# A change to a kernel

A Trainium2 kernel in raw Bass. Each change is traced through the code before it is run; then its result is given, and at the end why.

## The inputs

From the reference program:

~~~python
D_MODEL = 1024
BATCH = 1
SEQ = 512
DEPTH = 2
N_META = 16
BLOCK = 128
WINDOW = 128
RET_HEADS = 8
RET_QK_DIM = D_MODEL // 16
RET_V_DIM = D_MODEL // 8
ATT_Q_HEADS = 8
ATT_KV_HEADS = 2
ATT_GROUP = ATT_Q_HEADS // ATT_KV_HEADS
ATT_HEAD_DIM = D_MODEL // 16
ROPE_DIM = ATT_HEAD_DIM // 4
ROPE_THETA = 500000.0
XPOS_THETA = 10000.0
D_FF = 4 * D_MODEL
EPS = 1e-6
NEG_INF = -1e30
RET_QK = RET_HEADS * RET_QK_DIM
RET_V = RET_HEADS * RET_V_DIM
ATT_Q = ATT_Q_HEADS * ATT_HEAD_DIM
ATT_KV = ATT_KV_HEADS * ATT_HEAD_DIM
SPLITS = (RET_QK, RET_QK, RET_V, RET_V, ATT_Q, ATT_KV, ATT_KV, D_MODEL, D_MODEL)
D_IN = sum(SPLITS)
DEPTH_2 = 1
CHUNK = 64
MEM_LEN = 256
CONV_W = 4
GDN_HEADS = 4
GDN_DK = 128
GDN_DV = 128
GDN_QK = GDN_HEADS * GDN_DK
GDN_VD = GDN_HEADS * GDN_DV
LRU_DIM = D_MODEL // 2
LRU_BLOCKS = 8
LRU_BW = LRU_DIM // LRU_BLOCKS
LRU_C = 8.0
MIX_DIM = GDN_VD + LRU_DIM
IN_SPLITS = (3 * GDN_QK, GDN_VD, GDN_HEADS, GDN_HEADS, LRU_DIM, LRU_DIM)
XA_HEADS = 4
def setup_inputs(seed=0):
    out = dict(first_inputs(seed))
    for name, value in second_inputs(seed + 1).items():
        if name != "x":
            out[name + "_2"] = value
    return out
def setup_inputs(seed=0):
    import zlib
    import numpy as np
    out = dict(_drawn_inputs(seed))
    spreads = {}
    factors = {'attn_sink': 8.0,
     'gdn_norm_w_2': 5.519,
     'lru_conv_b_2': 5.298,
     'lru_ba_2': 8.0,
     'lru_bx_2': 8.0,
     'norm_xattn_w_2': 8.0,
     'norm_mem_w_2': 8.0,
     'norm_ffn_w_2': 10.461}
    for name, (base, spread) in spreads.items():
        noise = np.random.default_rng([zlib.crc32(name.encode()), seed]).standard_normal(out[name].shape)
        drawn = base * np.exp(spread * noise) if base else spread * noise
        out[name] = __import__('jax').numpy.asarray(drawn.astype(out[name].dtype))
    for name, factor in factors.items():
        out[name] = (out[name] * factor).astype(out[name].dtype)
    return out
~~~

## The kernel

This version passes the check below. Parts that the changes do not touch are left out, as marked.

~~~python
import concourse.bass as bass
from concourse import mybir
from contextlib import ExitStack
D, TT, NM = 1024, 528, 16
C_OFF, N = {}, 0
for _n, _w in [("ident", 128), ("ones", 128), ("onesm", 128), ("eps", 1), ("iota", 128), ("permR", 128), ("permA", 128),
               ("cosR", 528), ("sinR", 528), ("cosA", 528), ("sinA", 528), ("rel", 928),
               ("mA", 416), ("mB", 272), ("mC", 144), ("sel", 4)]:
    C_OFF[_n] = (N, _w)
    N += _w
C_W = N
C_S = 513
# ... lines 13 to 20 left out
JT = [(0, 16)] + [(16 + 128 * j, 128) for j in range(4)]
# ... lines 22 to 24 left out
        self.name, self.sem, self.n, self.known, self.seen = name, sem, 0, known, seen
    def tick(self, *event):
        self.n += 1
        if event:
            self.mark(*event)
        return 1
    def mark(self, *event):
        self.seen[self.name, event] = self.n
    def at(self, *event):
        return self.known.get((self.name, event), 1)
# ... lines 35 to 40 left out
    def take(self, *event):
        self.i = (self.i + 1) % len(self.slots)
        slot = self.slots[self.i]
        back = self.back(slot[2])
        slot[2] = event
        slot[3] += 1
        self.seen[self.name, event] = (slot[0], slot[1], slot[3])
        return slot[0], back
    def of(self, *event):
        return self.known.get((self.name, event), self.slots[0])[0]
# ... lines 51 to 54 left out
    def give(self, q, *event):
        self.seen.setdefault((self.name, "back", event), []).append((q.name, q.n))
# ... lines 57 to 61 left out
def program(nc, A, out, known, seen):
    F, U32, FR = mybir.dt.float32, mybir.dt.uint32, mybir.dt.float32r
    ALU, ACT, AX = mybir.AluOpType, mybir.ActivationFunctionType, mybir.AxisListType
    MUL, ADD, SUB, MAX, MIN = ALU.mult, ALU.add, ALU.subtract, ALU.max, ALU.min
    ctx = ExitStack()
    with ctx:
        MH = ctx.enter_context(nc.sbuf_tensor("MH", [128, MHW], F))
        PSM = ctx.enter_context(nc.psum_tensor("PSM", [128, 8, 512], F))
# ... lines 70 to 74 left out
        with nc.sbuf_tensor("CN", [128, C_W - C_S], F) as CN:
            with (nc.sbuf_tensor("QK", [128, 24 * TT], F) as QK,
                  nc.sbuf_tensor("WK", [128, 11696], F) as WK):
                pass
            with (nc.sbuf_tensor("SG", [128, 16 * TT], F) as SG,
# ... lines 80 to 82 left out
                  nc.sbuf_tensor("OA", [128, 8 * TT], FR) as OA):
                pass
            with (nc.sbuf_tensor("HD", [128, 16 * TT], FR) as HD,
                  nc.sbuf_tensor("FY", [128, 8 * TT], F) as FY,
                  nc.sbuf_tensor("FT", [128, 7 * TT], F) as FT):
                pass
        with (nc.sbuf_tensor("AB", [128, 128], FR) as AB,
              nc.sbuf_tensor("M", [128, STAGE - 128], F) as M):
            pass
        with nc.sbuf_tensor("LOW", [128, ME_OFF], F):
            with nc.sbuf_tensor("ME", [128, 4096], FR) as ME:
                pass
        with (nc.sbuf_tensor("AC", [128, 3 * 1024], FR) as AC,
              nc.sbuf_tensor("MQ", [128, STAGE - 3072], F) as MQ):
            pass
        with nc.sbuf_tensor("CH", [128, 3 * 1024], F) as CH:
# ... lines 99 to 101 left out
        def sem(name):
            return ctx.enter_context(nc.semaphore(name))
        T, V, S, G = (Progress(n, sem(n), known, seen) for n in ("pe_done", "dve_done", "act_done", "pool_done"))
# ... lines 105 to 122 left out
        at = [0]
# ... lines 124 to 130 left out
        oVec = oS_ + C_S
# ... lines 132 to 134 left out
        con = {n: MH[:, oS_ + o:oS_ + o + w] if o < C_S else CN[:, o - C_S:o - C_S + w] for n, (o, w) in C_OFF.items()}
# ... lines 136 to 142 left out
        ps = ring("ps", [0, 2, 4, 6])
        def pv(b, n, rows=128):
            return PSM[0:rows, b:b + 2, 0:264] if n == TT else PSM[0:rows, b, 0:n]
        def fv(ap, n):
            return ap.rearrange("p (a b) -> p a b", a=2) if n == TT else ap
        def segs(n):
            return [(0, 0, 264), (1, 264, 528)] if n == TT else [(0, 0, n)]
        def gemm(e, b, lhs, rhs, n, rows=128):
            for s, lo, hi in segs(n):
                for k in range(len(lhs)):
                    m = e.matmul(PSM[0:rows, b + s, 0:hi - lo], lhs[k], rhs[k][:, lo:hi],
                                 start=(k == 0), stop=(k == len(lhs) - 1))
            return m
        def part(e, b, lhs, rhs, n, k, of):
            for s, lo, hi in segs(n):
                m = e.matmul(PSM[:, b + s, 0:hi - lo], lhs, rhs[:, lo:hi],
                             start=(k == 0), stop=(k == of - 1), skip_group_check=True)
            return m
        order, first = [], {}
# ... lines 162 to 186 left out
        class Halves:
# ... lines 188 to 202 left out
            def act(self, e, k):
                for i in range(self.made.get("act", 0), min(k + 1, len(order))):
                    p, back = self.parts.take(i)
                    e.wait_ge(self.loaded[i % 3], 16 * (i // 3 + 1))
                    for q, v in back:
                        e.wait_ge(q.sem, v)
                    e.activation(p[:, 0:1024], self.raw.of(i), ACT.Copy).then_inc(S.sem, S.tick("w", i))
                    self.made["act"] = i + 1
            def dve(self, e, k):
                for i in range(self.made.get("dve", 0), min(k + 1, len(order))):
                    self.made["dve"] = i + 1
                    if i in self.pooled:
                        continue
                    p = self.parts.of(i)
                    e.wait_ge(S.sem, S.at("w", i))
                    e.tensor_tensor(p[:, 1024:2048], self.raw.of(i), p[:, 0:1024].bitcast(F), SUB).then_inc(
                        V.sem, V.tick("w", i))
                    self.raw.give(V, i)
# ... lines 221 to 226 left out
            def both(self, i, cols=128):
                p, k = self.parts.of(i), 1024 // cols
                return ([p[:, cols * j:cols * j + cols] for j in range(k)],
                        [p[:, 1024 + cols * j:1024 + cols * j + cols] for j in range(k)])
        W = Halves()
        def tile_pe(e, event, i, ws, xs, n, rows=128, ready=None, last=True):
            b, back = ps.take(*event)
            for q, v in back:
                e.wait_ge(q.sem, v)
            e.wait_ge(W.rest(i).sem, W.rest(i).at("w", i))
            (wh, wl), (xh_, xl_) = ws, xs
            kk = len(wh)
            for k in range(kk):
                if ready:
                    ready(k)
                for s_, lo, hi in segs(n):
                    dst = PSM[0:rows, b + s_, 0:hi - lo]
                    e.matmul(dst, wh[k], xh_[k][:, lo:hi], start=(k == 0), stop=False, skip_group_check=True)
                    e.matmul(dst, wh[k], xl_[k][:, lo:hi], start=False, stop=False, skip_group_check=True)
                    m = e.matmul(dst, wl[k], xh_[k][:, lo:hi], start=False, stop=(k == kk - 1), skip_group_check=True)
            m.then_inc(T.sem, T.tick(*event))
            if last:
                W.parts.give(T, i)
        def us(lo=0, n=TT):
            return [u[:, lo:lo + n] for u in uh], [u[:, lo:lo + n] for u in ul]
# ... lines 252 to 256 left out
        def halves_dve(e, tag, src, w, rs, tmps, n, between=lambda k: None):
# ... lines 258 to 271 left out
        def norm_act(e, tag, tiles, n, rs, sqs, scale, ready, count=8):
# ... lines 273 to 275 left out
                    e.wait_ge(T.sem, T.at("ss", tag, k - len(sqs)))
                e.activation(sqs[k % len(sqs)][:, 0:n], tiles[k], ACT.Square).then_inc(S.sem, S.tick("sq", tag, k))
            rstd_act(e, tag, n, rs, scale, "ss", count - 1)
        def rstd_act(e, tag, n, rs, scale, *done):
            e.preload_act_table(ACT.Ln)
            e.wait_ge(T.sem, T.at(done[0], tag, *done[1:]))
            e.activation(fv(rs[:, 0:n], n), pv(ps.of("ss", tag), n), ACT.Ln, bias=eps, scale=scale).then_inc(S.sem, S.tick())
            ps.give(S, "ss", tag)
            e.wait_ge(S.sem, S.n)
            e.activation(rs[:, 0:n], rs[:, 0:n], ACT.Exp, scale=-0.5).then_inc(S.sem, S.tick("rstd", tag))
# ... lines 286 to 296 left out
                                       op1=MUL).then_inc(V.sem, V.tick("scaled", tag, k))
        def cut(n):
            return [(0, 264), (264, 528)] if n == TT else [(0, n // 2), (n // 2, n)]
        def bank(b, n, h):
            lo, hi = cut(n)[h]
            return PSM[:, b + h, 0:hi - lo] if n == TT else PSM[:, b, lo:hi]
        class Sums:
# ... lines 304 to 308 left out
            def square(self, e, h, k, src):
# ... lines 310 to 312 left out
                e.activation(self.buf(h, k), src, ACT.Square).then_inc(S.sem, S.tick("sq", self.tag, h, k))
            def add(self, e, h, k):
                if k:
# ... lines 316 to 319 left out
                    e.tensor_tensor(a, a, self.buf(h, k), ADD).then_inc(G.sem, G.tick("acc", self.tag, h, k))
            def total(self, e, h, b):
                e.wait_ge(G.sem, G.at("acc", self.tag, h, 7))
                lo, hi = self.cut[h]
                e.matmul(PSM[:, b, 0:hi - lo], con["ones"], self.buf(h, 0), start=True, stop=True,
                         skip_group_check=True).then_inc(T.sem, T.tick("total", self.tag, h))
        def pieces(o):
            return PIECES.get(o, [])
        at[0] = 0
        oQR, oKR, oV, oQA, oKA, oVA = (place(4 * TT), place(4 * TT), place(5 * 1024), place(4 * TT), place(TT + 16),
                                       place(640))
        qr = [QK[:, oQR + k * TT:oQR + k * TT + TT] for k in range(4)]
        kr = [QK[:, oKR + k * TT:oKR + k * TT + TT] for k in range(4)]
# ... lines 333 to 335 left out
        vR = QK[:, oV:oV + 5120].rearrange("p (j n) -> p j n", j=5)
        vA = QK[:, oVA:oVA + 640].rearrange("p (j n) -> p j n", j=5)
        wt = lambda i: WK[:, i * TT:i * TT + TT]
        sq3, rsX = [wt(i) for i in range(3)], wt(3)
        means = [(WK[:, 3 * TT + 16 * t:3 * TT + 16 * t + 2], WK[:, 3 * TT + 16 * t + 2:3 * TT + 16 * t + 10]) for t in range(4)]
# ... lines 341 to 349 stand in the diff
        pt_b = lambda i, half: PT[:, (2 * i + half) * 256:(2 * i + half) * 256 + 256]
        pt_m = lambda half: WK[0:16, oX + 2448 + 256 * half:oX + 2704 + 256 * half]
        tiny = [WK[:, oX + 2960 + i * 8:oX + 2960 + i * 8 + (8 if i < 3 else 16)] for i in range(4)]
        oah = [OA[:, k * TT:k * TT + TT] for k in range(4)]
        oal = [OA[:, (4 + k) * TT:(4 + k) * TT + TT] for k in range(4)]
        qm = WK[:, oX + 3008:oX + 3072]
# ... lines 356 to 359 left out
            return PSM[:, b, 0:64 if n < 0 else 512].rearrange("p (a q) -> p a q", a=4)
        goh = [GOH[:, k * TT:k * TT + TT] for k in range(8)]
        gol = [GOL[:, k * TT:k * TT + TT] for k in range(8)]
# ... lines 363 to 369 stand in the diff
        def toks():
            return [(128, [13], lambda j, nj: vA[0:nj, j, :])] + [
                (256, [14 + 2 * c, 15 + 2 * c], lambda j, nj, c=c: vR[0:nj, j, 256 * c:256 * c + 256]) for c in range(4)]
        def in_pe(e, l):
            if l == 0:
                b, back = ps.take("ss", ("pre", l))
                e.wait_ge(con_in, 32)
                e.wait_ge(V.sem, V.at("acc", ("pre", l), 7))
                gemm(e, b, [con["ones"]], [sq3[0]], TT).then_inc(T.sem, T.tick("ss", ("pre", l), 7))
# ... lines 379 to 381 left out
            def perm(r):
                dst, kind, lo = rots(l)[r]
# ... lines 384 to 390 left out
                gemm(e, b, [con["perm" + kind]], [rx[r % 3][:, 0:m]], m).then_inc(T.sem, T.tick("perm", l, r))
            def tok(t):
                n, cs, _ = toks()[t]
# ... lines 394 to 414 left out
        def in_act(e, l):
            i0 = first["in", l]
            if l == 0:
                for k in range(8):
# ... lines 419 to 421 left out
                    e.activation(ut[(k - 1) % 3] if k else sq3[0], hT[k], ACT.Square).then_inc(S.sem, S.tick("sq", ("pre", l), k))
# ... lines 423 to 426 left out
                e.activation(all_, all_, ACT.Exp).then_inc(S.sem, S.tick("lg"))
# ... lines 428 to 431 left out
            def tok(t):
                n, cs, dst = toks()[t]
                W.act(e, i0 + cs[-1] + 2)
                for j, (j0, nj) in enumerate(JT):
                    if j % 2:
                        e.wait_ge(T.sem, T.at("tok", l, t, j))
                        e.activation(dst(j, nj), PSM[0:nj, ps.of("tok", l, t, j), 0:n],
                                     ACT.Copy).then_inc(S.sem, S.tick("tok", l, t, j))
                        ps.give(S, "tok", l, t, j)
            for r, (dst, kind, lo) in enumerate(rots(l)):
# ... lines 442 to 445 left out
                    e.wait_ge(G.sem, G.at("cos", l, r - 3))
                    e.wait_ge(T.sem, T.at("perm", l, r - 3))
                e.activation(fv(rx[r % 3][:, 0:m], m), pv(ps.of("rot", l, r), m), ACT.Copy).then_inc(S.sem, S.tick("x", l, r))
# ... lines 449 to 456 stand in the diff
            if l == 0:
                for k in range(1, 8):
                    e.wait_ge(S.sem, S.at("sq", ("pre", l), k))
                    if k > 1:
                        e.wait_ge(V.sem, V.n)
                    e.tensor_tensor(sq3[0], sq3[0], ut[(k - 1) % 3], ADD).then_inc(V.sem, V.tick("acc", ("pre", l), k))
# ... lines 463 to 465 left out
            def sin(r):
                dst, kind, lo = rots(l)[r]
# ... lines 468 to 475 left out
                e.tensor_tensor(dst[:, lo:], dst[:, lo:], y[:, 0:m], ADD).then_inc(V.sem, V.tick("rot", l, r))
            def tok(t):
                n, cs, dst = toks()[t]
                W.dve(e, i0 + cs[-1] + 2)
                for j, (j0, nj) in enumerate(JT):
                    if j % 2 == 0:
                        e.wait_ge(T.sem, T.at("tok", l, t, j))
                        e.tensor_copy(dst(j, nj), PSM[0:nj, ps.of("tok", l, t, j), 0:n]).then_inc(
# ... lines 484 to 489 left out
            if l == 0:
                e.wait_ge(S.sem, S.at("lg"))
                for i in (0, 2):
                    ap = MH[:, oVec + 80 + 8 * i:oVec + 88 + 8 * i]
                    e.tensor_scalar(ap, ap, -1.0, None, MUL).then_inc(V.sem, V.tick())
            for t in range(1, 5):
# ... lines 496 to 503 stand in the diff
            e.wait_ge(S.sem, S.at("tok", l, t, 3))
            for (r, j0, j1), m in zip(((16, 0, 1), (128, 1, 5)), means[t - 1]):
                x = vR[0:r, j0:j1, c:c + 256].rearrange("p j (a n) -> p j a n", a=2)
                y = m[0:r].rearrange("p (j a) -> p j a", a=2)
                e.wait_ge(V.sem, V.n)
                e.tensor_reduce(y, x, AX.X, ADD).then_inc(V.sem, V.tick())
                e.wait_ge(V.sem, V.n)
# ... lines 511 to 528 stand in the diff
            else:
                e.wait_ge(cn_in, 32)
            for r, (dst, kind, lo) in enumerate(rots(l)):
                e.wait_ge(S.sem, S.at("x", l, r))
                e.tensor_tensor(dst[:, lo:], rx[r % 3][:, 0:TT - lo], con["cos" + kind][:, lo:],
                                MUL).then_inc(G.sem, G.tick("cos", l, r))
            stage_end(G, ("in", l))
# ... lines 536 to 637 stand in the diff
            after_all(e, ("in", l))
# ... lines 639 to 645 stand in the diff
        def shape(n):
            if n < 0:
                return 0, 64, [(0, 144)], con["mC"], [1], 0, 16
            q0 = 16 + 128 * n
            if n == 0:
                return q0, 128, [(0, 272)], con["mB"], [1, 2], 0, 16
            if n == 1:
                return q0, 128, [(0, 400)], con["mA"][:, 0:400], [1, 2, 3], 0, 16
            if n == 2:
                return q0, 128, [(144, 544)], con["mA"][:, 16:416], [2, 3, 4], 384, 0
# ... lines 656 to 658 left out
        def queries(n, a, half):
            p0 = 64 * half
# ... lines 661 to 667 left out
        def turned_out(l, s, half):
            n, a = steps(l)[s]
            nq, nb, bank = shape(n)[1], len(shape(n)[4]), ps.of("at", l, s) + half
# ... lines 671 to 674 left out
        def att_pe(e, l):
# ... lines 676 to 678 left out
            def scores(s):
                n, a = st_[s]
                q0, nq, ks, mask, blk, om, ob = shape(n)
                b, back = ps.take("as", l, s)
                for q, v in back:
                    e.wait_ge(q.sem, v)
                if n in (-1, 2):
                    e.wait_ge(G.sem, G.at("meta queries" if n < 0 else "meta keys", l))
                o = 0
                for lo, hi in ks:
                    for half in range(2):
                        m = e.matmul(PSM[0:nq, b + half, o:o + hi - lo], queries(n, a, half),
                                     kx[64 * half:64 * half + 64, lo:hi], start=True, stop=True, skip_group_check=True)
                    o += hi - lo
                m.then_inc(T.sem, T.tick("as", l, s))
# ... lines 694 to 706 left out
                m.then_inc(T.sem, T.tick("at", l, s))
            def values(s):
# ... lines 709 to 711 left out
                if n < 0 or a == 1:
                    _, back = heads_out.take("ao", l, n)
# ... lines 714 to 738 left out
        def att_pool(e, l):
# ... lines 740 to 747 left out
            for s, (n, a) in enumerate(steps(l)):
                o, nq = keys(n), shape(n)[1]
                if s >= 3:
                    e.wait_ge(T.sem, T.at("at", l, s - 3))
                src = sink[:, :, a]
                if n < 0:
                    e.wait_ge(V.sem, V.at("sinks"))
                    src = tiny[3][:, 8:10]
# ... lines 756 to 799 left out
                    e.wait_ge(T.sem, T.at("at", l, s - 2))
# ... lines 801 to 819 left out
                    e.wait_ge(T.sem, T.at("gate", l, f))
                    e.activation(fv(sg[f][:, 0:n], n), pv(ps.of("gate", l, f), n), ACT.Copy).then_inc(
                        S.sem, S.tick("gate", l, f))
# ... lines 823 to 832 left out
                    e.wait_ge(T.sem, T.at("at", l, s - 2))
# ... lines 834 to 840 left out
        def fill_pe(e, l, f):
            c0 = 16 * l
            i = first["fill", l] + 8 + f
            tile_pe(e, ("gate", l, f), i, W.both(i), us(c0, TT - c0), TT - c0)
        def mix_pe(e, l):
            c0 = 16 * l
# ... lines 847 to 970 left out
            def scaled(h, k):
                lo, hi = cut(n)[h]
                e.wait_ge(S.sem, S.at("rstd", ("post", l), h))
                e.scalar_tensor_tensor(out=mo[k][:, lo:hi], in0=mo[k][:, lo:hi], scalar=vec(4 * l + 1, k),
                                       in1=tm[5][:, lo:hi], op0=MUL, op1=MUL).then_inc(V.sem, V.tick())
                e.wait_ge(V.sem, V.n)
                x = hT[k][:, c0 + lo:c0 + hi]
                e.tensor_tensor(x, x, mo[k][:, lo:hi], ADD).then_inc(V.sem, V.tick("h1", l, h, k))
# ... lines 979 to 1033 left out
                e.wait_ge(T.sem, T.at("gate", l, f))
# ... lines 1035 to 1099 left out
        def ff_pe(e, l):
            c0 = 16 * l
# ... lines 1102 to 1134 left out
        def ff_act(e, l):
            c0 = 16 * l
# ... lines 1137 to 1182 left out
        def ff_dve(e, l):
            c0 = 16 * l
# ... lines 1185 to 1208 left out
            def down(g):
                for d in range(8):
                    if d % 2 == 0:
                        W.dve(e, first["down", l, g] + d // 2 + 2)
                    y, src = fv(fy[d][:, 0:n], n), pv(ps.of("down", l, g, d), n)
# ... lines 1214 to 1232 left out
        at[0] = 128
        oq, ok, ov, oz, oxr, ogt = (place(2048) for _ in range(6))
        okt, ovt, owt, ost, oT = place(2048), place(2048), place(2048), place(512), place(10 * 512)
        at[0] = STAGE - 2048 - 416 - C2_W
# ... lines 1237 to 1241 left out
        q_, k_, v_, z_, xr, gt, ktm, vtm, atn, nwT = (four(o) for o in (oq, ok, ov, oz, oxr, ogt, okt, ovt, oat, owt))
# ... lines 1243 to 1262 left out
        osq_ = UF[:, 4 * TT:4 * TT + 1024]
        ors_ = UF[:, 6 * TT:6 * TT + 1024]
        Kx = [sb(ok + i * 256, 256) for i in range(8)]
# ... lines 1266 to 1272 stand in the diff
        def conv_of(o):
            return (xr[o], 88 + 4 * o, 104 + o) if o < 4 else ((q_ + k_ + v_)[o - 4], 40 + 4 * (o - 4), None)
        def add_dve(e, tag):
            for o in range(8):
                W.dve(e, first[tag] + o + 3)
                e.wait_ge(T.sem, T.at(tag, o))
                e.tensor_tensor(xT[o], PSM[:, ps.of(tag, o), 0:T2], xT[o], ADD).then_inc(V.sem, V.tick(tag, o))
                ps.give(V, tag, o)
        def mxp_pe(e):
# ... lines 1282 to 1286 left out
            def lru(i):
# ... lines 1288 to 1292 left out
                for n in range(2):
                    gemm(e, b + n, [sb(owl + 512 * n + 128 * i, 128)], [xr[i]], T2).then_inc(T.sem, T.tick("lru", i, n))
# ... lines 1295 to 1307 left out
            dst = PSM[0:8, b, 0:T2]
# ... lines 1309 to 1335 left out
            e.matmul(PSM[:, b, 16:32], con["ones"], g, start=True, stop=True,
                     skip_group_check=True).then_inc(T.sem, T.tick("gc"))
# ... lines 1338 to 1368 left out
        def mxp_act(e):
# ... lines 1370 to 1395 left out
            def logs(p):
# ... lines 1397 to 1482 left out
            e.wait_ge(T.sem, T.at("ss", "xm", 7))
            e.activation(mrs, PSM[:, ps.of("ss", "xm"), 0:256], ACT.Ln, bias=eps, scale=1.0 / D).then_inc(S.sem, S.tick())
# ... lines 1485 to 1499 left out
                e.wait_ge(V.sem, V.at("scaled", "xm", k))
# ... lines 1501 to 1627 left out
        def half_pe(e, event, i, h, k0, ready=None):
# ... lines 1629 to 1824 left out
                e.wait_ge(T.sem, T.at("row", j))
# ... lines 1826 to 1833 left out
                e.wait_ge(S.sem, S.at("decay", j))
# ... lines 1835 to 1888 left out
                e.activation(E, PSM[:, ps.of("row", j), 0:512], ACT.Exp).then_inc(S.sem, S.tick("E", j))
# ... lines 1890 to 1893 left out
                    e.activation(hs(N1, h), hs(N1, h), ACT.Exp, bias=ngc[:, c:c + 1]).then_inc(S.sem, S.tick("decay", j))
# ... lines 1895 to 1931 left out
            def scaled(j, w):
                Aa, X, N1, Kb, E = bufs[w]
                for h in range(4):
                    c = 4 * j + h
                    e.tensor_scalar(hs(Kb, h), hs(ktm[j], h), bg[:, c:c + 1], None, MUL).then_inc(G.sem, G.tick())
                yield
                e.wait_ge(G.sem, G.n)
                for h in range(4):
                    c = 4 * j + h
                    e.tensor_scalar(hs(ktm[j], h), hs(ktm[j], h), dl[:, c:c + 1], None, MUL).then_inc(G.sem, G.tick())
                yield
                for h in range(4):
                    c = 4 * j + h
                    e.tensor_scalar(hs(vtm[j], h), hs(vtm[j], h), beta[:, c:c + 1], None, MUL).then_inc(
                        G.sem, G.tick("ready", j))
                yield
# ... lines 1948 to 2152 left out
        at[0] = 0
# ... lines 2154 to 2182 left out
        at[0] = oGb + 8192
# ... lines 2184 to 2190 left out
        iota = con["iota"]
# ... lines 2192 to 2273 left out
            def scores(n):
                for c in range(4):
                    b, back = ps.take("sc", n, c)
                    for q, v in back:
                        e.wait_ge(q.sem, v)
                    if (n, c) == (ORDER[0], 0):
                        e.wait_ge(S.sem, S.at("pq", 15))
                        e.wait_ge(keys_in, 16)
                    for i in range(4):
                        hp = 4 * c + i
                        m = e.matmul(PSM[:, b, 128 * i:128 * i + 128], Qp[hp][:, 128 * n:128 * n + 128],
                                     qb(oKeys + 128 * hp, 128), start=True, stop=True, skip_group_check=True)
                    m.then_inc(T.sem, T.tick("sc", n, c))
# ... lines 2287 to 2307 left out
                    m.then_inc(T.sem, T.tick("on", i4))
# ... lines 2309 to 2373 left out
                e.wait_ge(T.sem, T.at("on", four_at(n, t8) + 1))
# ... lines 2375 to 2382 left out
                e.wait_ge(V.sem, V.at("gated", i))
# ... lines 2384 to 2527 left out
                        e.wait_ge(T.sem, T.at("on", i4 - 4))
# ... lines 2529 to 2589 left out
                e.tensor_tensor(x, x, ggate[i % 4][:, 0:TD], MUL).then_inc(V.sem, V.tick("gated", i))
# ... lines 2591 to 2604 left out
                    e.tensor_tensor(few[0][1], con["ident"][:, 0:64], con["ident"][:, 64:128], ADD).then_inc(V.sem, V.tick())
                    e.tensor_reduce(few[1][1], con["ident"].rearrange("p (q c) -> p c q", q=4), AX.X, ADD).then_inc(
                        V.sem, V.tick())
# ... lines 2608 to 2621 left out
            e.wait_ge(V.sem, V.at("scaled", "f", k))
# ... lines 2623 to 2635 left out
                    e.wait_ge(T.sem, T.at("on", i4 - 4))
# ... lines 2637 to 2752 left out
    for name, half, theta, rot in (("R", 32, 10000.0, 64), ("A", 8, 500000.0, 16)):
# ... lines 2754 to 2789 left out
    def put(n, a, at=0):
# ... lines 2791 to 2804 left out
    I = {k: np.asarray(v) for k, v in inputs.items()}
# ... lines 2806 to 2857 left out
    shape = (1024, 512)
    known = {}
    for _ in range(2):
# ... lines 2861 to 2864 left out
        before, known = known, {}
# ... lines 2866 to 2870 left out
~~~

## The check

Each version is built for the chip and then run in the instruction-level simulator with its race detector on. The run must end, and the outputs must be finite and agree with the reference within bounds. A version can fail by a data race, a semaphore race, a deadlock, NaN or inf, wrong values, a read of memory that it has not written, or a refusal by the build. The simulator fills memory that was never written with NaN and refuses most reads of bytes that still belong to an earlier tile.

## Change 1, to the kernel above

~~~diff
--- before.py
+++ after.py
@@ -341,9 +341,20 @@
         rx, ry, ut = [wt(4 + i) for i in range(3)], [wt(7 + i) for i in range(2)], [wt(9 + i) for i in range(3)]
         oS = [wt(i) for i in range(8)]
         oX = 8 * TT
-        DT = [WK[:, oX + i * 928:oX + i * 928 + 928] for i in range(2)]
-        sd = [WK[:, oX + 1856 + i * TT:oX + 1856 + i * TT + TT] for i in range(6)]
-        sq2 = [WK[:, oX + 1856 + (6 + i) * TT:oX + 1856 + (7 + i) * TT] for i in range(2)]
+        oP = [oX]
+        def wk(n):
+            a = oP[0]
+            oP[0] += n
+            assert oP[0] <= oX + 7472
+            return WK[:, a:a + n]
+        gx, sq2 = [wk(TT) for _ in range(3)], [wk(TT) for _ in range(2)]
+        sd, sdm = [wk(512) for _ in range(2)], wk(32)
+        qdF, qdB, kdF, kdB, SF, SB = wk(512), wk(TT), wk(512), wk(512), wk(512), wk(512)
+        DT, PF, PB = wk(256), wk(128), wk(128)
+        lgP, nlB, g128, decF, decB, decF0 = wk(8), wk(4), wk(8), wk(8), wk(8), wk(8)
+        lgP2, g1282 = (x.rearrange("p (d a) -> p d a", d=2) for x in (lgP, g128))
+        hs = lambda ap, h: ap[:, 128 * h:128 * h + 128]
+        flat = PSM[:, :, :].rearrange("p b n -> p (b n)")
         sc_r = [WK[:, oX + i * 816:oX + i * 816 + 816] for i in range(3)]
         sc2 = lambda s: sc_r[s % 3].rearrange("p (h c) -> p h c", h=2)
         PT = QK[:, 14 * TT:14 * TT + 1536]
@@ -363,7 +374,6 @@
         sg = [SG[:, k * TT:k * TT + TT] for k in range(16)]
         tm = [TM[:, k * TT:k * TT + TT] for k in range(6)]
         mo = [QK[:, (16 + k) * TT:(17 + k) * TT] for k in range(8)]
-        gx = [WK[:, oX + 1856 + (8 + i) * TT:oX + 1856 + (9 + i) * TT] for i in range(2)]
         def rots(l):
             c0 = 16 * l
             return ([(d, "R", c0) for d in qr] + [(d, "R", 0) for d in kr] + [(d, "A", c0) for d in qa] + [(ka, "A", 0)])
@@ -449,8 +459,9 @@
                 ps.give(S, "rot", l, r)
             for t in range(5):
                 tok(t)
-                if t in (2, 3):
-                    decays_act(e, l, t - 2)
+                if t == 2:
+                    prepared_act(e, l)
+                    decays_act(e, l, 0)
             stage_end(S, ("in", l))
         def in_dve(e, l):
             i0 = first["in", l]
@@ -496,8 +507,9 @@
                 tok(t)
                 if t < 4:
                     centred_dve(e, l, t)
-                if t < 3:
-                    logs_dve(e, l, t - 1)
+                if t == 1:
+                    prepared_dve(e, l)
+                    logs_dve(e, l, 0)
             stage_end(V, ("in", l))
         def centred_dve(e, l, t):
             c = 256 * (t - 1)
@@ -511,18 +523,43 @@
                 e.scalar_tensor_tensor(out=x, in0=y.unsqueeze(3).to_broadcast([r, j1 - j0, 2, 128]),
                                        scalar=-1.0 / 128, in1=x, op0=MUL, op1=ADD).then_inc(
                                            V.sem, V.tick("centred", l, t))
-        def logs_dve(e, l, h):
-            if h < 8:
-                dt = DT[h % 2]
+        def logs_of(l):
+            c = oVec + 80 + 16 * l
+            return MH[:, c:c + 16].rearrange("p (d a two) -> p d a two", d=2, two=2)
+        def prepared_dve(e, l):
+            e.wait_ge(V.sem, V.n)
+            for half in range(2):
+                r = slice(64 * half, 64 * half + 64)
+                e.tensor_copy(lgP2[r], logs_of(l)[r, :, :, half]).then_inc(V.sem, V.tick())
+            e.wait_ge(V.sem, V.n)
+            e.tensor_scalar(nlB, lgP2[:, 1, :], -128.0, None, MUL).then_inc(V.sem, V.tick("prepared", l))
+        def prepared_act(e, l):
+            c = oVec + 80 + 16 * l
+            f_, b_, p = MH[:, c:c + 8], MH[:, c + 8:c + 16], con["rel"]
+            e.wait_ge(V.sem, V.at("prepared", l))
+            e.activation(g1282[:, 0, :], lgP2[:, 0, :], ACT.Exp, scale=128.0).then_inc(S.sem, S.tick())
+            e.activation(g1282[:, 1, :], lgP2[:, 1, :], ACT.Exp, scale=-128.0).then_inc(S.sem, S.tick())
+            e.activation(decF, f_, ACT.Exp, scale=p[:, 527:528]).then_inc(S.sem, S.tick())
+            e.activation(decB, b_, ACT.Exp, scale=p[:, 400:401]).then_inc(S.sem, S.tick())
+            e.activation(decF0[0:16], f_[0:16], ACT.Exp, scale=p[0:16, 415:416]).then_inc(S.sem, S.tick("prepared", l))
+        def logs_dve(e, l, a):
+            if a < 4:
+                rel = con["rel"][:, 400:528]
                 e.wait_ge(V.sem, V.n)
-                e.tensor_scalar(dt, con["rel"], lg(l, 0, h), None, MUL).then_inc(V.sem, V.tick())
+                for half in range(2):
+                    e.tensor_scalar(hs(DT, half), rel, lg(l, 0, 2 * a + half), None, MUL).then_inc(V.sem, V.tick())
                 e.wait_ge(V.sem, V.n)
-                e.scalar_tensor_tensor(out=dt, in0=con["rel"], scalar=lg(l, 1, h), in1=dt, op0=MUL,
-                                       op1=MIN).then_inc(V.sem, V.tick("logs", l, h))
-        def decays_act(e, l, h):
-            if h < 8:
-                e.wait_ge(V.sem, V.at("logs", l, h))
-                e.activation(DT[h % 2], DT[h % 2], ACT.Exp).then_inc(S.sem, S.tick("decays", l, h))
+                for half in range(2):
+                    e.scalar_tensor_tensor(out=hs(DT, half), in0=rel, scalar=lg(l, 1, 2 * a + half), in1=hs(DT, half),
+                                           op0=MUL, op1=MIN).then_inc(V.sem, V.tick("logs", l, a))
+        def decays_act(e, l, a):
+            if a < 4:
+                e.wait_ge(V.sem, V.at("logs", l, a))
+                e.activation(DT, DT, ACT.Exp).then_inc(S.sem, S.tick())
+                e.activation(PF, con["iota"], ACT.Exp, bias=lgP2[:, 0, a:a + 1], scale=lgP2[:, 0, a:a + 1]).then_inc(
+                    S.sem, S.tick())
+                e.activation(PB, con["iota"], ACT.Exp, bias=nlB[:, a:a + 1], scale=lgP2[:, 1, a:a + 1]).then_inc(
+                    S.sem, S.tick("decays", l, a))
         def in_pool(e, l):
             if l == 1:
                 after_all(e, ("ff", 0))
@@ -536,102 +573,204 @@
         def lg(l, d, h):
             c = oVec + 80 + 16 * l + 8 * d + h
             return MH[:, c:c + 1]
-        def head(h, j, nj, c0):
-            a, p0 = h // 2, 64 * (h % 2)
-            return kr[a][p0:p0 + 64, JT[j][0]:JT[j][0] + nj], qr[a][p0:p0 + 64, c0:]
         def ret_pe(e, l):
             c0 = 16 * l
             n = TT - c0
             e.wait_ge(V.sem, V.at("rot", l, 12))
-            for h in range(9):
-                if h < 8:
-                    for j, (j0, nj) in enumerate(JT):
-                        k_, q_ = head(h, j, nj, c0)
-                        b, back = ps.take("score", l, h, j)
-                        for q, v in back:
-                            e.wait_ge(q.sem, v)
-                        gemm(e, b, [k_], [q_], n, rows=nj).then_inc(T.sem, T.tick("score", l, h, j))
-                if h >= 1:
-                    i = first["fill", l] + h - 1
-                    tile_pe(e, ("g", l, h - 1), i, W.both(i), us(c0, n), n)
-                    b, back = ps.take("ss", ("ret", l, h - 1))
-                    for q, v in back:
-                        e.wait_ge(q.sem, v)
-                    e.wait_ge(S.sem, S.at("dev2", l, h - 1))
-                    gemm(e, b, [con["onesm"]], [sq2[(h - 1) % 2][:, 0:n]], n).then_inc(
-                        T.sem, T.tick("var", ("ret", l, h - 1)))
-                if h < 8:
-                    b, back = ps.take("ret", l, h)
-                    for q, v in back:
-                        e.wait_ge(q.sem, v)
-                    e.wait_ge(V.sem, V.at("centred", l, 1 + h // 2))
-                    for j, (j0, nj) in enumerate(JT):
-                        e.wait_ge(V.sem, V.at("decay", l, h, j))
-                        part(e, b, vR[0:nj, j, 128 * h:128 * h + 128], sd[(5 * h + j) % 6][0:nj, :], n, j,
-                             5).then_inc(T.sem, T.tick("ret", l, h, j))
+            def taken(*event):
+                b, back = ps.take(*event)
+                for q, v in back:
+                    e.wait_ge(q.sem, v)
+                return b
+            def keys_turned(a):
+                b = taken("kt", l, a)
+                for j, (j0, nj) in enumerate(JT):
+                    dst = PSM[0:16, b + 1, 0:128] if j == 0 else PSM[:, b, 128 * j - 128:128 * j]
+                    m = e.transpose(dst, kr[a][:, j0:j0 + nj], con["ident"])
+                    if l == 0 and j in (1, 3):
+                        half = j // 2
+                        p0 = 64 * half
+                        e.matmul(PSM[0:16, b + 1, 128 + 16 * half:144 + 16 * half], kr[a][p0:p0 + 64, 0:16],
+                                 qr[a][p0:p0 + 64, 0:16], start=True, stop=True, skip_group_check=True)
+                m.then_inc(T.sem, T.tick("kt", l, a))
+            def scores(a):
+                b = taken("score", l, a)
+                for j, (j0, nj) in enumerate(JT[1:]):
+                    for half in range(2):
+                        p0 = 64 * half
+                        m = e.matmul(PSM[:, b + half, 128 * j:128 * j + 128], kr[a][p0:p0 + 64, j0:j0 + 128],
+                                     qr[a][p0:p0 + 64, j0:j0 + 128], start=True, stop=True, skip_group_check=True)
+                m.then_inc(T.sem, T.tick("score", l, a))
+            def states(a):
+                b = taken("kv", l, a)
+                e.wait_ge(V.sem, V.at("centred", l, 1 + a))
+                e.wait_ge(V.sem, V.at("kd", l, a))
+                for j, (j0, nj) in enumerate(JT):
+                    for bank, kd, at_ in ((b, kdF, j), (b + 1, kdB, j - 1)):
+                        if 0 <= at_ < 4:
+                            for half in range(2):
+                                h, p0 = 2 * a + half, 64 * half
+                                m = e.matmul(PSM[p0:p0 + 64, bank, 128 * at_:128 * at_ + 128],
+                                             kd[0:nj, 128 * at_ + p0:128 * at_ + p0 + 64],
+                                             vR[0:nj, j, 128 * h:128 * h + 128], start=True, stop=True, skip_group_check=True)
+                m.then_inc(T.sem, T.tick("kv", l, a))
+            def outputs(a):
+                b2 = [taken("ret", l, 2 * a + half) for half in range(2)]
+                e.wait_ge(V.sem, V.at("decay", l, a))
+                e.wait_ge(V.sem, V.at("qd", l, a))
+                e.wait_ge(V.sem, V.at("state", l, a))
+                for j in range(l, 5):
+                    at_, w = (496, 16) if j == 0 else (384 + 128 * j, 128)
+                    dst = [flat[:, 512 * b + at_:512 * b + at_ + w] for b in b2]
+                    nj = JT[j][1]
+                    for half in range(2):
+                        h = 2 * a + half
+                        x = sdm[0:16, 16 * half:16 * half + 16] if j == 0 else hs(sd[half], j - 1)
+                        m = e.matmul(dst[half], vR[0:nj, j, 128 * h:128 * h + 128], x, start=True, stop=False,
+                                     skip_group_check=True)
+                    if j:
+                        for half in range(2):
+                            r = slice(64 * half, 64 * half + 64)
+                            m = e.matmul(dst[half], hs(SF, j - 1)[r], hs(qdF, j - 1)[r], start=False, stop=(j == 4),
+                                         skip_group_check=True)
+                    if j < 4:
+                        for half in range(2):
+                            r = slice(64 * half, 64 * half + 64)
+                            m = e.matmul(dst[half], hs(SB, j)[r], qdB[r, at_ - 496:at_ - 496 + w], start=False, stop=True,
+                                         skip_group_check=True)
+                m.then_inc(T.sem, T.tick("ret", l, a))
+            def variance(h):
+                b = taken("ss", ("ret", l, h))
+                e.wait_ge(S.sem, S.at("dev2", l, h))
+                gemm(e, b, [con["onesm"]], [sq2[h % 2][:, 0:n]], n).then_inc(T.sem, T.tick("var", ("ret", l, h)))
+            def gate(h):
+                i = first["fill", l] + h
+                tile_pe(e, ("g", l, h), i, W.both(i), us(c0, n), n)
+            for a in range(5):
+                if a < 4:
+                    keys_turned(a)
+                    scores(a)
+                if a >= 1:
+                    variance(2 * a - 2)
+                    variance(2 * a - 1)
+                if a < 4:
+                    gate(2 * a)
+                    states(a)
+                    gate(2 * a + 1)
+                    outputs(a)
             stage_end(T, ("ret", l))
         def ret_act(e, l):
             n = TT - 16 * l
             after_all(e, ("in", l))
-            for h in range(9):
-                if h >= 1:
-                    decays_act(e, l, h + 1)
-                    W.act(e, first["fill", l] + h - 1 + 3)
-                    e.preload_act_table(ACT.Silu)
-                    e.wait_ge(T.sem, T.at("g", l, h - 1))
-                    if h >= 3:
-                        e.wait_ge(G.sem, G.at("gated", l, h - 3))
-                    e.activation(fv(gx[(h - 1) % 2][:, 0:n], n), pv(ps.of("g", l, h - 1), n), ACT.Silu).then_inc(
-                        S.sem, S.tick("g", l, h - 1))
-                    ps.give(S, "g", l, h - 1)
-                    rstd_act(e, ("ret", l, h - 1), n, sq2[(h - 1) % 2], 1.0, "var")
-                if h < 8:
-                    e.wait_ge(T.sem, T.at("ret", l, h, 4))
-                    e.activation(fv(oS[h][:, 0:n], n), pv(ps.of("ret", l, h), n), ACT.Copy).then_inc(
-                        S.sem, S.tick("o", l, h))
-                    if h >= 2:
-                        e.wait_ge(V.sem, V.at("normed", l, h - 2))
-                    e.activation(fv(sq2[h % 2][:, 0:n], n), pv(ps.of("ret", l, h), n), ACT.Square).then_inc(
-                        S.sem, S.tick("dev2", l, h))
-                    ps.give(S, "ret", l, h)
+            for a in range(5):
+                if a >= 1:
+                    for h in (2 * a - 2, 2 * a - 1):
+                        rstd_act(e, ("ret", l, h), n, sq2[h % 2], 1.0, "var")
+                    e.wait_ge(V.sem, V.at("qd", l, a - 1))
+                    decays_act(e, l, a)
+                if a < 4:
+                    for h in (2 * a, 2 * a + 1):
+                        W.act(e, first["fill", l] + h + 3)
+                        if h == 2 * a:
+                            e.preload_act_table(ACT.Silu)
+                        e.wait_ge(T.sem, T.at("g", l, h))
+                        if h >= 3:
+                            e.wait_ge(G.sem, G.at("gated", l, h - 3))
+                        e.activation(fv(gx[h % 3][:, 0:n], n), pv(ps.of("g", l, h), n), ACT.Silu).then_inc(
+                            S.sem, S.tick("g", l, h))
+                        ps.give(S, "g", l, h)
+                    for h in (2 * a, 2 * a + 1):
+                        b = ps.of("ret", l, h)
+                        o = flat[:, 512 * b + 1024 - n:512 * b + 1024]
+                        e.wait_ge(T.sem, T.at("ret", l, a))
+                        if h >= 2:
+                            e.wait_ge(V.sem, V.at("normed", l, h - 2))
+                        e.activation(sq2[h % 2][:, 0:n], o, ACT.Square).then_inc(S.sem, S.tick("dev2", l, h))
+                        e.activation(oS[h][:, 0:n], o, ACT.Copy).then_inc(S.sem, S.tick("o", l, h))
+                        ps.give(S, "ret", l, h)
             stage_end(S, ("ret", l))
         def ret_dve(e, l):
-            c0 = 16 * l
-            n = TT - c0
+            n = TT - 16 * l
             after_all(e, ("in", l))
-            def decays(h, js):
-                dt = DT[h % 2]
-                for j in js:
-                    j0, nj = JT[j]
-                    e.wait_ge(T.sem, T.at("score", l, h, j))
-                    if j == 0:
-                        e.wait_ge(S.sem, S.at("decays", l, h))
-                    i = 5 * h + j
-                    if i >= 6:
-                        e.wait_ge(T.sem, T.at("ret", l, (i - 6) // 5, (i - 6) % 5))
-                    win = dt[0:nj, c0 - j0 + 400:c0 - j0 + 400 + n]
-                    e.scalar_tensor_tensor(out=fv(sd[i % 6][0:nj, 0:n], n), in0=pv(ps.of("score", l, h, j), n, nj),
-                                           scalar=0.125, in1=fv(win, n), op0=MUL, op1=MUL).then_inc(
-                                               V.sem, V.tick("decay", l, h, j))
-                    ps.give(V, "score", l, h, j)
+            def keys_decayed(a):
+                b = ps.of("kt", l, a)
+                e.wait_ge(T.sem, T.at("kt", l, a))
+                if a == 0:
+                    e.wait_ge(S.sem, S.at("prepared", l))
+                def scaled(r, dst, src, dec, m):
+                    e.tensor_tensor(dst[0:r].rearrange("p (j two d) -> p j two d", j=m, two=2),
+                                    src.rearrange("p (j two d) -> p j two d", j=m, two=2),
+                                    dec[0:r, 2 * a:2 * a + 2].unsqueeze(1).unsqueeze(3).to_broadcast([r, m, 2, 64]),
+                                    MUL).then_inc(V.sem, V.tick("kd", l, a))
+                scaled(16, kdF[:, 0:128], PSM[0:16, b + 1, 0:128], decF0, 1)
+                scaled(128, kdF[:, 128:512], PSM[:, b, 0:384], decF, 3)
+                scaled(128, kdB, PSM[:, b, 0:512], decB, 4)
+            def decays(a):
+                e.wait_ge(S.sem, S.at("decays", l, a))
+                if l == 0:
+                    b = ps.of("kt", l, a)
+                    for half in range(2):
+                        e.scalar_tensor_tensor(out=sdm[0:16, 16 * half:16 * half + 16],
+                                               in0=PSM[0:16, b + 1, 128 + 16 * half:144 + 16 * half], scalar=0.125,
+                                               in1=hs(DT, half)[0:16, 0:16], op0=MUL, op1=MUL).then_inc(V.sem, V.tick())
+                ps.give(V, "kt", l, a)
+                e.wait_ge(T.sem, T.at("score", l, a))
+                for half in range(2):
+                    e.scalar_tensor_tensor(out=sd[half].rearrange("p (j q) -> p j q", j=4),
+                                           in0=PSM[:, ps.of("score", l, a) + half, :].rearrange("p (j q) -> p j q", j=4),
+                                           scalar=0.125, in1=hs(DT, half).unsqueeze(1).to_broadcast([128, 4, 128]), op0=MUL,
+                                           op1=MUL).then_inc(V.sem, V.tick("decay", l, a))
+                ps.give(V, "score", l, a)
+            def queries_decayed(a):
+                def scaled(dst, src, p, m):
+                    e.scalar_tensor_tensor(out=dst.rearrange("p (j q) -> p j q", j=m),
+                                           in0=src.rearrange("p (j q) -> p j q", j=m), scalar=0.125,
+                                           in1=p.unsqueeze(1).to_broadcast([128, m, p.shape[1]]), op0=MUL,
+                                           op1=MUL).then_inc(V.sem, V.tick("qd", l, a))
+                scaled(qdF, qr[a][:, 16:528], PF, 4)
+                scaled(qdB[:, 16:400], qr[a][:, 16:400], PB, 3)
+                if l == 0:
+                    scaled(qdB[:, 0:16], qr[a][:, 0:16], PB[:, 112:128], 1)
+            def states(a):
+                b = ps.of("kv", l, a)
+                e.wait_ge(T.sem, T.at("kv", l, a))
+                for k in range(5 - l if l == 0 else 4):
+                    if k < 4:
+                        kv = PSM[:, b, 128 * k:128 * k + 128]
+                        if k == 0:
+                            e.tensor_copy(hs(SF, 0), kv).then_inc(V.sem, V.tick())
+                        else:
+                            e.wait_ge(V.sem, V.n - 1)
+                            e.scalar_tensor_tensor(out=hs(SF, k), in0=hs(SF, k - 1), scalar=g1282[:, 0, a:a + 1], in1=kv,
+                                                   op0=MUL, op1=ADD).then_inc(V.sem, V.tick("state", l, a))
+                    if k < (4 if l == 0 else 3):
+                        kv = PSM[:, b + 1, 384 - 128 * k:512 - 128 * k]
+                        if k == 0:
+                            e.tensor_copy(hs(SB, 3), kv).then_inc(V.sem, V.tick())
+                        else:
+                            e.wait_ge(V.sem, V.n - 1)
+                            e.scalar_tensor_tensor(out=hs(SB, 3 - k), in0=hs(SB, 4 - k), scalar=g1282[:, 1, a:a + 1], in1=kv,
+                                                   op0=MUL, op1=ADD).then_inc(V.sem, V.tick("state", l, a))
+                ps.give(V, "kv", l, a)
             def normed(h):
                 o = oS[h]
                 e.wait_ge(S.sem, S.at("rstd", ("ret", l, h)))
                 e.tensor_tensor(o[:, 0:n], o[:, 0:n], sq2[h % 2][:, 0:n], MUL).then_inc(V.sem, V.tick("normed", l, h))
-            for h in range(9):
-                if h < 8:
-                    decays(h, (0, 1))
-                if h >= 2:
-                    normed(h - 2)
-                if h < 8:
-                    decays(h, (2, 3, 4))
-                    if h >= 1:
-                        logs_dve(e, l, h + 1)
-                    else:
-                        centred_dve(e, l, 4)
-                if h >= 1:
-                    W.dve(e, first["fill", l] + h - 1 + 3)
-            normed(7)
+            for a in range(5):
+                if a < 4:
+                    keys_decayed(a)
+                if a == 0:
+                    centred_dve(e, l, 4)
+                if a >= 1:
+                    normed(2 * a - 2)
+                    normed(2 * a - 1)
+                if a < 4:
+                    decays(a)
+                    queries_decayed(a)
+                    W.dve(e, first["fill", l] + 2 * a + 3)
+                    states(a)
+                    logs_dve(e, l, a + 1)
+                    W.dve(e, first["fill", l] + 2 * a + 4)
             stage_end(V, ("ret", l))
         def ret_pool(e, l):
             n = TT - 16 * l
@@ -639,7 +778,7 @@
             for h in range(8):
                 e.wait_ge(S.sem, S.at("g", l, h))
                 e.wait_ge(V.sem, V.at("normed", l, h))
-                e.tensor_tensor(oS[h][:, 0:n], oS[h][:, 0:n], gx[h % 2][:, 0:n], MUL).then_inc(G.sem, G.tick("gated", l, h))
+                e.tensor_tensor(oS[h][:, 0:n], oS[h][:, 0:n], gx[h % 3][:, 0:n], MUL).then_inc(G.sem, G.tick("gated", l, h))
             stage_end(G, ("ret", l))
         def steps(l):
             return ([(-1, 0)] if l == 0 else []) + [(n, a) for n in range(4) for a in range(4)]
@@ -1266,7 +1405,6 @@
         Vv = sb(owt, 2048).rearrange("p (j n) -> p j n", j=2)
         c44 = lambda ap: ap.rearrange("p (j n) -> p j n", n=4)
         hv = lambda ap: ap.rearrange("p (h c) -> p h c", h=4)
-        hs = lambda ap, h: ap[:, 128 * h:128 * h + 128]
         lev = lambda n: c2["lev"][:, 128 * n:128 * n + 128].unsqueeze(1).to_broadcast([128, 4, 128])
         bufs = [[sb(oT + 2560 * i + 512 * n, 512) for n in range(5)] for i in range(2)]
         ident4 = con["ident"].unsqueeze(1).to_broadcast([128, 4, 128])
~~~

### Trace

1. Hunks in order.
 - Layout: `DT`, `sd`, `sq2`, `gx` move to a bump allocator `wk` from `oX`=4224. New names include `sdm`, `qdF`, `qdB`, `kdF`, `kdB`, `SF`, `SB`, `PF`, `PB`, `lgP`, `nlB`, `g128`, `decF`, `decB`, `decF0`, `flat` and an early `hs`.
 - The old `gx` of two tiles goes.
 - `in_act` and `in_dve` run `prepared_*` and one `decays`/`logs` step.
 - `logs_dve` and `decays_act` work per head pair `a`, and `head` goes.
 - `ret_pe`, `ret_act` and `ret_dve` become chunked: ring `ps` events `kt`, `score`, `kv`, `ret`, `ss`, `g`.
 - `ret_pool` uses `gx[h % 3]`; the late `hs` goes.

2. Space. gx 1584, sq2 1056 (2640), sd 1024 (3664), sdm 32 (3696), qdF 512 (4208), qdB 528 (4736), four of 512 (6784), DT/PF/PB 512 (7296), small ones 8+4+8+8+8+8=44 (7340). The assert allows 7472, and 4224+7472=11696, the width of `WK`. It fits.

3. Can in-phase writes hit live tiles? `ut` ends at `wt(11)`, relative 2112. DT, PF, PB and the small tables start at 6784. `gx` and `sq2` overlap `wt(8..12)`, but are written only after `after_all(e, ("in", l))`. `means[3]` lies in `oS[3]`. `centred_dve(4)` runs on DVE before `decays(0)`, and ACT writes `oS[3]` only after T "ret" 1, which waits V "decay" 1. Closed.

4. Decay algebra. The old window `c0 - j0 + 400` with MIN means `rel[p,c] = c-400-p`, with forward logs negative and backward positive. Column 527 gives 127-p (`decF`), 400 gives -p (`decB`), 415 gives 15-p (`decF0`). `PF` = exp(lgF(i+1)) and `PB` = exp(lgB(i-128)), if `iota` counts 0..127 (its filling is left out). Meta queries need distance 16-i, and `PB[:, 112+i]` gives it. All exponents are at most 0, so no overflow. `rel[:, 400:528]` is the in-block difference.

5. Who writes them first? The negation in `in_dve` precedes t=1. `prepared_dve` waits `V.n`, copies, waits again, then writes `nlB`. ACT waits "prepared" before reading `lgP2` and "logs" before exponentiating DT. DVE waits S "prepared" at a=0. CN reaches ACT through V: the old `logs_dve` read `rel` on DVE in the same place; the DVE wait itself is in left-out lines.

6. Ring of four slots A..D (banks 0, 2, 4, 6, up to rotation). a=0: kt A, score B, g0 C, kv D, g1 A, ret0 B, ret1 C. a=1: kt D, score A, ss0 B, ss1 C, g2 D, kv A, g3 B, ret2 C, ret3 D. Is there a cycle?
 - g1 needs kt0 back: `decays(0)` needs only score0 and S "decays" 0. ret0 needs score0 back; ret1 needs g0's Silu.
 - a=1: kt1 needs kv0 back (`states(0)`), score1 needs g1's Silu, ss0 and ss1 need ACT's copies. g2 needs kt1 back from `decays(1)`, which follows `normed(0)` and `normed(1)`. Those need variances 0 and 1, issued by PE before g2. S "decays" 1 follows the rstd pair and V "logs" 1, done at the end of a=0.
 - kv1 needs score1, g3 needs ss0, ret2 needs ss1, ret3 needs g2: all released without later PE work. Trips 2 and 3 repeat this with rotated slots; a=4 only takes two ss slots.

7. Weight halves. ACT runs `W.act(fill+h+3)` before Silu h, the old distance. DVE takes fill+3 before `states(0)` and fill+4 after. ACT produces 3 before waiting g0 and 4 before waiting g1. Were `parts` as short as three slots, entry 4 would need g1, which needs only kt0 back. Middle trip a=1: fill+5 needs g2 at most, and g2 waits on `decays(1)`, which DVE has already issued. No cycle.

8. WAR on shared buffers. kdF, kdB, qdF, qdB, sd, sdm, SF and SB are single copies read by PE. DVE's first act in trip a is to wait T "kt" a, which PE issues after kv a-1 and ret a-1. The Trainium skill states that matmuls complete in program order (TensorE page), so that one count covers all. PF and PB rewrites wait V "qd" a-1. DT rewrites follow `wait_ge(V.sem, V.n)`. `gx[h%3]` waits "gated" h-3, and `sq2[h%2]` waits "normed" h-2.

9. `states` recurrence. Ticks: SF0 n, SB3 n+1; at k=1 `V.n - 1` = n covers SF0. SF1 makes n+2, and `V.n - 1` = n+1 covers SB3. The pattern holds to k=3. For l=1, SF3 waits past SB1's tick minus one, which is SF2. SF(k) feeds block k+1 and SB(j) holds blocks after j, matching `hs(SF, j - 1)` and `hs(SB, j)`. l=1 omits SB0 and never reads it, since j starts at 1.

10. Shapes. kdF takes j=0 in columns 0:128 (16 rows) and j=1..3 from transposed columns 0:384; kdB takes j=1..4. `unsqueeze(1).unsqueeze(3)` to [r,m,2,64] has three free dims, like the centred op. qdB index `at_ - 496` gives 0:16, 16:144, 144:272, 272:400: all written, 0:16 only when l=0 reads it.

11. Output layout. For j=1..4 `384 + 128*j` gives 512..1024, the whole second bank; j=0 gives 496..512, in the first bank. No matmul crosses a bank. ACT reads the last n of 1024 contiguous columns, 528 or 512, exactly what was written.

12. Accumulate bits. Does a `start=True` for block j+1 in the same bank lose a partial sum? Block j is finished before it, since SF and SB parts come before the next j, and the halves use separate slots. In `kv` every matmul is start and stop. j=4 stops on SF; j=0 stops on SB.

13. Row tiles in one bank. The Trainium skill's PSUM page says two TensorE writes from different row tiles into one bank × quadrant may collide. Scores put half 0 in bank b and half 1 in b+1. In `keys_turned` the two small matmuls share bank b+1, but full-array transposes j=2 and j=3 stand between them. In `outputs` SF and SB halves go to separate banks. For j=0, l=0, sdm half 1 (rows 0:16) and SB half 1 (rows 64:128) share a bank. SB half 0 lies between them on rows 0:64, overlapping the sdm tile's rows, so it has to follow the sdm matmul through those rows. That is the thinnest spot; no printed line shows it failing. `kv` writes use column tiles 0 and 64, with row start 0 throughout.

14. Operand legality. GpSimd touches only `oS` and `gx`. Every DVE op has at most one PSUM input, and two-SBUF-input ops start at partition 0. Transposes are fp32 in and out. Bias and scale are [P,1] views. `hs` is the same function, defined earlier. Left-out users of `sd` or `DT`, or a later rebinding of a new name, cannot be examined.

15. Weighing. No certain fault appears. The riskiest new accesses are the single-copy kd/SF/SB/sd buffers, closed by DVE's wait on T "kt" a. Behind that come the j=0 row-tile pair and the unseen name uses. The forecast is that the kernel passes.

Verdict before the run: it passes the check (chance of passing: 75 in 100).

### Result

The version failed with a data race.

~~~text
PsumBankConflict: PSUM bank conflict (core 0): PE WRITE(PSM) and the earlier PE WRITE(PSM) both use PSUM bank 1, partitions 0-31, and nothing orders them: the earlier instruction is PE instruction #1255 and engine PE is only synchronized with PE instructions through #1180. PSUM collision: two Tensor Engine matmuls from different row tiles (stationary operands at SBUF partitions 0 and 64, tiling mode 64x32) write the same PSUM bank quadrant (partitions 0-15 and 0-15) without ordering. The PE array runs different row tiles of one tiling mode concurrently; on trn2 this is NRT error 1004 (PSUM_COLLISION) at 4 or more fp32 columns per matmul and silently wrong sums at 1-2 columns.
Prior Instruction I-1418 :  PE Matmult out=[dt.float32@PSM_set+640:[[4096, 16], [1, 16]]] in=[dt.float32@QK_set:[[12672, 64], [1, 16]], dt.float32@QK_set+2112:[[12672, 64], [1, 16]]] start_tensor_calc=True stop_tensor_calc=True tile_size=(64, 32) tile_position=(0, 0) 
Current Instruction I-1421 :  PE Matmult out=[dt.float32@PSM_set+656:[[4096, 16], [1, 16]]] in=[dt.float32@QK_set+811008:[[12672, 64], [1, 16]], dt.float32@QK_set+813120:[[12672, 64], [1, 16]]] start_tensor_calc=True stop_tensor_calc=True tile_size=(64, 32) tile_position=(64, 0) 
~~~

## Trying a fix

The message names two PE writes to PSUM bank 1, partitions 0-15: I-1418 from QK partition 0 and I-1421 from partition 64, both in mode 64x32. They are the two meta matmuls of `keys_turned`, new in this change: `PSM[0:16, b + 1, 128 + 16 * half:...]` with `p0 = 64 * half`. Step 13 closed this pair by the transposes between them; they write elsewhere and the message grants them no ordering, PE being synchronized only through #1180. A repair must make half 1 wait for half 0's completion. Bank b is filled by four 128-column transposes, so a separate bank is not free in this slot. In `outputs`, j=0 puts `sdm` on low rows and SB half 1 on rows 64:128 into one bank, resting on the same argument; it gets the same wait.

~~~diff
--- before.py
+++ after.py
@@ -591,6 +591,10 @@
                         half = j // 2
                         p0 = 64 * half
-                        e.matmul(PSM[0:16, b + 1, 128 + 16 * half:144 + 16 * half], kr[a][p0:p0 + 64, 0:16],
-                                 qr[a][p0:p0 + 64, 0:16], start=True, stop=True, skip_group_check=True)
+                        if half:
+                            e.wait_ge(T.sem, T.n)
+                        x = e.matmul(PSM[0:16, b + 1, 128 + 16 * half:144 + 16 * half], kr[a][p0:p0 + 64, 0:16],
+                                     qr[a][p0:p0 + 64, 0:16], start=True, stop=True, skip_group_check=True)
+                        if half == 0:
+                            x.then_inc(T.sem, T.tick())
                 m.then_inc(T.sem, T.tick("kt", l, a))
             def scores(a):
@@ -634,4 +638,7 @@
                             m = e.matmul(dst[half], hs(SF, j - 1)[r], hs(qdF, j - 1)[r], start=False, stop=(j == 4),
                                          skip_group_check=True)
+                    else:
+                        m.then_inc(T.sem, T.tick())
+                        e.wait_ge(T.sem, T.n)
                     if j < 4:
                         for half in range(2):
~~~

Half 0 now raises `pe_done` on completion and half 1 waits for that count, so the two row tiles cannot overlap; the j=0 pair in `outputs` is ordered likewise. PE waits only on its own earlier matmul, so no cycle arises. The eight extra ticks move later counts, which `T.at` and the rings record anew. What remains is a second fault in the chunked retention that the early stop hid, such as wrong decay values. Chance of passing: 73 in 100.

The patched version passed the check.

The run confirms that the patched version passes, though not on a chip. The wait between the halves cures the reported pair. The `outputs` wait, untested alone, likely adds order not needed, since the `sdm` and SB matmuls differ in row count and so likely in tiling mode. "a separate bank is not free in this slot" is too strong: moving the j=4 transpose to free columns of bank b+1, with the DVE reads changed to match, opens bank b for half 1, so a wait is not the only repair. The second fault that the try named as remaining did not appear.

## Why change 1 failed

The message and the PSUM page give the rule: different row tiles of one tiling mode may not write one bank × quadrant unordered, and software must supply the order. Before the change each head's score against one key block took its own `ps` slot, and reuse waited for its reader.

The page measured such collisions, with an error at four or more columns. Whether two full-array transposes between the writes keep them apart on a chip was not run, so harm is unclear.

The trace in hindsight. The forecast was wrong at step 13. It found the exact pair, "the two small matmuls share bank b+1", and took issue order through intervening work for ordering. The Trainium skill's TensorE page says matmuls start and complete in program order yet lets row tiles run concurrently, and its PSUM page leaves synchronization between row tiles to software.

The same step called the j=0 pair in `outputs` the thinnest spot. The failing run stopped before it could say anything of that pair, and the patched version puts a wait there, so neither run tests it without one. `sdm` has 16 rows and `SB` 64, hence likely different tiling modes, which the message's rule does not cover. Step 15 then ranked the single-copy buffers first and the `outputs` pair behind them, and did not list the pair that failed.

To carry over. When matmuls with K of 64 or less at different start partitions are added, list each one's bank, output quadrant and row tile. Where two row tiles of one mode write the same bank × quadrant, move one of them to another bank or quadrant or put a semaphore wait between them, and do not count full-array matmuls issued between them as ordering for the checker.
